# A change to a kernel

A Trainium2 kernel in Tile. Each change is traced through the code before it is run; then its result is given, and at the end why.

## The inputs

From the reference program:

~~~python
D_MODEL = 1024
BATCH = 1
SEQ = 2048
DEPTH = 1
MEM_LEN = 256
HEAD_DIM = 64
CHUNK = 128
A_GROUPS = 4
A_WIDTH = D_MODEL // 2
A_GROUP_W = A_WIDTH // A_GROUPS
SWA_HEADS = 4
SWA_KV_HEADS = 2
SWA_WIDTH = SWA_HEADS * HEAD_DIM
SWA_KV_WIDTH = SWA_KV_HEADS * HEAD_DIM
WINDOW = 128
MEM_HEADS = 4
MEM_WIDTH = MEM_HEADS * HEAD_DIM
MIX_WIDTH = A_WIDTH + SWA_WIDTH + MEM_WIDTH
IN_WIDTH = 2 * A_WIDTH + SWA_WIDTH + 2 * SWA_KV_WIDTH + MEM_WIDTH + MIX_WIDTH
N_BUCKETS = 32
MAX_DISTANCE = 128
EPS = 1e-6
NEG = -1e30
kernel_name = "hymba_gmlp_swa_sink_memxattn_layer"
_drawn_inputs = setup_inputs
def setup_inputs(seed: int = 0) -> dict:
    key = jax.random.key(seed)
    ks = jax.random.split(key, 16)
    f32 = jnp.float32
    x = jax.random.normal(ks[0], (BATCH, SEQ, D_MODEL), f32)
    mem = jax.random.normal(ks[1], (BATCH, MEM_LEN, D_MODEL), f32)
    pre_norm_g = 1.0 + 0.05 * jax.random.normal(ks[2], (DEPTH, D_MODEL), f32)
    post_norm_g = 1.0 + 0.05 * jax.random.normal(ks[3], (DEPTH, D_MODEL), f32)
    mem_norm_g = 1.0 + 0.05 * jax.random.normal(ks[4], (DEPTH, D_MODEL), f32)
    w_in = jax.random.normal(ks[5], (DEPTH, D_MODEL, IN_WIDTH), f32) * D_MODEL ** -0.5
    w_mem_kv = jax.random.normal(ks[6], (DEPTH, D_MODEL, 2 * MEM_WIDTH), f32) * D_MODEL ** -0.5
    v_norm_g = 1.0 + 0.05 * jax.random.normal(ks[7], (DEPTH, A_WIDTH), f32)
    v_norm_b = 0.02 * jax.random.normal(ks[8], (DEPTH, A_WIDTH), f32)
    w_spatial = jax.random.normal(ks[9], (DEPTH, A_GROUPS, CHUNK, CHUNK), f32) * CHUNK ** -0.5
    b_spatial = 1.0 + 0.1 * jax.random.normal(ks[10], (DEPTH, A_GROUPS, CHUNK), f32)
    attn_sinks = 0.5 * jax.random.normal(ks[11], (DEPTH, SWA_HEADS), f32)
    rel_bias = 0.5 * jax.random.normal(ks[12], (N_BUCKETS, SWA_HEADS), f32)
    w_out = jax.random.normal(ks[13], (DEPTH, MIX_WIDTH, D_MODEL), f32) * MIX_WIDTH ** -0.5
    return {"x": x, "mem": mem, "pre_norm_g": pre_norm_g, "post_norm_g": post_norm_g,
            "mem_norm_g": mem_norm_g, "w_in": w_in, "w_mem_kv": w_mem_kv,
            "v_norm_g": v_norm_g, "v_norm_b": v_norm_b, "w_spatial": w_spatial,
            "b_spatial": b_spatial, "attn_sinks": attn_sinks, "rel_bias": rel_bias,
            "w_out": w_out}
def setup_inputs(seed=0):
    import zlib
    import numpy as np
    out = dict(_drawn_inputs(seed))
    spreads = {}
    factors = {'mem_norm_g': 8.0,
     'v_norm_g': 16.544,
     'v_norm_b': 42.891,
     'attn_sinks': 64.0,
     'b_spatial': 5.411,
     'rel_bias': 8.0}
    for name, (base, spread) in spreads.items():
        noise = np.random.default_rng([zlib.crc32(name.encode()), seed]).standard_normal(out[name].shape)
        drawn = base * np.exp(spread * noise) if base else spread * noise
        out[name] = __import__('jax').numpy.asarray(drawn.astype(out[name].dtype))
    for name, factor in factors.items():
        out[name] = (out[name] * factor).astype(out[name].dtype)
    return out
~~~

## The kernel

This version passes the check below. Parts that the changes do not touch are left out, as marked.

~~~python
import math
from contextlib import ExitStack, contextmanager
import concourse.bass as bass
import concourse.tile as tile
from concourse import mybir
from concourse.masks import make_identity
from concourse._compat import with_exitstack
F32 = mybir.dt.float32
F32R = mybir.dt.float32r
AF = mybir.ActivationFunctionType
ALU = mybir.AluOpType
AX = mybir.AxisListType
P = 128
D = 1024
KC = D // P
SEQ = 2048
TS = 512
NT = SEQ // TS
MEM = 256
EPS = 1e-6
NEG = -1e30
GELU_A = 0.044715
GELU_C = math.sqrt(2.0 / math.pi)
SCRATCH = 1024
SCALE = 64 ** -0.5
U_V, U_SV, U_K, U_Q, U_MQ, U_Z, U_U, U_O, U_MK, U_MV = 0, 4, 5, 6, 8, 10, 18, 22, 30, 32
N_UNITS = 34
W_OPS = ("B11", "B21", "B22", "T1", "T2", "T3", "T4")
STORE_AFTER = 6
TURN_SLOT = 30
A_SLOTS0, A_SLOTS = (14, 5, 8, 13, 35, 8, 11), (7, 5, 8, 13, 27, 7, 11)
@with_exitstack
def kernel_body(
    ctx: ExitStack,
# ... lines 35 to 48 left out
):
    nc = tc.nc
    PSUM = bass.MemoryType.PSUM
    hp = ctx.enter_context(tc.tile_pool(name="hp", bufs=1))
    wp = ctx.enter_context(tc.tile_pool(name="wp", bufs=4))
    phase = ctx.enter_context(ExitStack())
    cp = phase.enter_context(tc.tile_pool(name="cp", bufs=1))
    sp = phase.enter_context(tc.tile_pool(name="sp", bufs=2))
    tiny = phase.enter_context(tc.tile_pool(name="tiny", bufs=2))
    ps_mm = ctx.enter_context(tc.tile_pool(name="ps_mm", bufs=4, space=PSUM))
    ps_t = ctx.enter_context(tc.tile_pool(name="ps_t", bufs=4, space=PSUM))
    dram = ctx.enter_context(tc.tile_pool(name="dram", bufs=1, space=bass.MemoryType.DRAM))
    ctx.enter_context(tc.manual_schedule(engines={mybir.EngineType.PE, mybir.EngineType.SP}))
    def f32(ap):
        return ap.bitcast(F32)
    def split(hi, lo, src, lo_engine=None):
        nc.scalar.copy(hi, src)
        (lo_engine or nc.vector).tensor_tensor(lo, src, f32(hi), ALU.subtract)
    order = []
    for t in range(NT):
        order += [(U_V + j, t) for j in range(4)] + [(U_SV, t), (U_K, t), (U_Q, t), (U_Q + 1, t)]
        order += [(U_MQ, t), (U_MQ + 1, t), (U_Z + 4, t), (U_Z + 5, t)]
        if t == 0:
            order += [(U_MK, t), (U_MK + 1, t), (U_MV, t), (U_MV + 1, t)]
        order += [(U_U, t), (U_Z, t), (U_U + 1, t), (U_Z + 1, t), (U_Z + 6, t), (U_Z + 7, t),
                  (U_U + 2, t), (U_Z + 2, t), (U_U + 3, t), (U_Z + 3, t)]
    order += [("T2", 0), ("T2", 1), ("T3", 0), ("T3", 1)]
    ready = {}
    split_d = dram.tile([U_O, P, 2, D], F32, name="split_d")
    stored_at = {u: 1 if u < U_SV else NT if u < U_MQ else 0 for u in range(U_O)}
    wo_d = {op: dram.tile([2, P, 2, D], F32, name=f"wo_{op}") for op in W_OPS}
    yd = dram.tile([NT, KC, P, TS], F32, name="yd")
    sums_d = {n: dram.tile([4, P, TS], F32, name=f"sd_{n}") for n in ("S1", "S4")}
    made, stores = set(), []
    def raw_tile(name, shape=(P, D)):
        return wp.tile(list(shape), F32, tag="wraw", name=name, bufs=3)
    def load_unit(i):
        u, t = order[i]
        if u in wo_d or t > stored_at.get(u, 0):
            return
        raws[i] = raw_tile(f"wraw_{t}_{u}")
        for c in (slice(0, 512), slice(512, D)) if i == 0 else (slice(0, D),):
            nc.sync.dma_start(raws[i][:, c], wst[u][:, c])
            yield
    def split_unit(i):
        u, t = order[i]
        w = wp.tile([P, 2, D], F32R, tag="whl", name=f"whl_{t}_{u}")
        ready[u, t] = w
        if i not in raws:
            nc.sync.dma_start(f32(w), wo_d[u][t] if u in wo_d else split_d[u])
            return
        raw = raws.pop(i)
        for c in (slice(0, 512), slice(512, D)) if i == 0 else (slice(0, D),):
            split(w[:, 0, c], w[:, 1, c], raw[:, c], nc.vector if (i % 3 == 2 and i > 14) or i == 0 else nc.gpsimd)
        if stored_at.get(u) == t:
            stores.append((i, u, w))
    raws, loaded, halved = {}, [0], [0]
    def weight_unit(u, t):
        i = order.index((u, t))
        while halved[0] < min(i + 4, len(order)):
            if loaded[0] == halved[0]:
                list(load_unit(loaded[0]))
                loaded[0] += 1
            split_unit(halved[0])
            halved[0] += 1
        while loaded[0] < min(i + 5, len(order)):
            list(load_unit(loaded[0]))
            loaded[0] += 1
        while stores and stores[0][0] <= i:
            _, v, w = stores.pop(0)
            nc.sync.dma_start(split_d[v], f32(w))
        return ready.pop((u, t))
    def rms_rstd(ss, n, eps, name, tag=""):
        c = ss.shape[-1]
        a = tiny.tile([P, c], F32, tag=f"rs_a{c}", name=f"rsa_{name}")
        nc.vector.tensor_scalar(a, ss, 1.0 / n, eps, ALU.mult, ALU.add)
        r = tiny.tile([P, c], F32, tag=f"rs_r{c}{tag}", name=f"rsr_{name}")
        nc.gpsimd.tensor_tensor(r, a, mhalf[:, :c], ALU.pow)
        return r
    hTs = [hp.tile([P, 2, KC, TS], F32R, name=f"hT{i}") for i in range(2)]
    ident = cp.tile([P, P], F32, name="ident")
    make_identity(nc, ident)
    turn = cp.tile([P, P], F32, name="turn")
    nc.gpsimd.memset(turn, 0.0)
    nc.gpsimd.affine_select(turn, turn, [[1, P]], ALU.not_equal, 1.0, base=1 - P, channel_multiplier=1)
    mhalf = tiny.tile([P, 4], F32, tag="mhalf", name="mhalf", bufs=1)
    nc.vector.memset(mhalf, -0.5)
    colt = tiny.tile([P, 24], F32, tag="colt", name="colt", bufs=1)
    nc.scalar.dma_start(colt, cols)
    rel_t = tiny.tile([33, 4], F32, tag="rel_t", name="rel_t", bufs=1)
    hot_t = sp.tile([33, 383], F32, tag="xk", name="hot_t", bufs=2)
    nc.scalar.dma_start(rel_t, rel)
    nc.scalar.dma_start(hot_t, hot)
    warm = ps_t.tile([P, P], F32, tag="t", name="warm")
    for _ in range(8):
        nc.tensor.matmul(warm, ident, ident, start=True, stop=True)
    g_pre, g_mem = colt[:, 0:8], colt[:, 8:16]
    def token_stats(t):
        ss = tiny.tile([P, 4], F32, tag="ss", name=f"ss_{t}")
        for i in range(4):
            if t > 0:
                xs = raw_tile(f"xs_{t}_{i}")
            elif i % 2 == 0:
                xp = sp.tile([P, 2, D], F32, tag="vhat", name=f"xp_{i}", bufs=1)
            if t == 0:
                xs = xp[:, i % 2, :]
            r0 = t * TS + i * P
            nc.sync.dma_start(xs, x[r0 : r0 + P, :])
            nc.scalar.activation(xs, xs, AF.Square, accum_out=ss[:, i : i + 1])
            if i < 3:
                yield
        yield rms_rstd(ss, D, EPS, f"x{t}", "x")
    def along(rstd, t):
        bc = ps_t.tile([P, TS], F32, tag="t", name=f"bc_{t}")
        for i in range(4):
            nc.tensor.matmul(bc[:, i * P : (i + 1) * P], rstd[:, i : i + 1].broadcast_to([P, P]),
                             ident, start=True, stop=True)
        bcs = sp.tile([P, TS], F32, tag="bcs", name=f"bcs_{t}", bufs=2)
        nc.vector.tensor_copy(bcs, bc)
        return bcs
    def split_h(xk, t, k, bcs):
        hT = hTs[t % 2]
        g = g_pre[:, k : k + 1]
        if bcs is None:
            nc.scalar.mul(hT[:, 0, k, :], xk, g)
            nc.vector.scalar_tensor_tensor(hT[:, 1, k, :], xk, g, f32(hT[:, 0, k, :]), ALU.mult, ALU.subtract)
        else:
            nc.vector.scalar_tensor_tensor(xk, xk, g, bcs, ALU.mult, ALU.mult)
            split(hT[:, 0, k, :], hT[:, 1, k, :], xk)
    def load_h(t, k, bcs):
        xk = sp.tile([P, TS], F32, tag="xk", name=f"xk_{t}_{k}", bufs=2)
        nc.sync.dma_start(xk, xT[t, k])
        split_h(xk, t, k, bcs)
    late = {}
    def group(w, t, tag, pool=None, slot=None, scaled=True):
        ps = (pool or ps_mm).tile([P, TS], F32, tag="t" if pool else "mm", name=f"g_{tag}")
        n = 0
        hT = hTs[t % 2]
        for k in range(KC):
            for wi, hi in ((0, 0), (0, 1), (1, 0)):
                nc.tensor.matmul(ps, w[:, wi, k * P : (k + 1) * P], hT[:, hi, k, :],
                                 start=(n == 0), stop=(n == 3 * KC - 1))
                n += 1
            if slot and k % 2 and k < KC - 1:
                slot(k // 2)
        if t == 0 and scaled:
            sc = sp.tile([P, TS], F32, tag="a", name=f"sc_{tag}", bufs=3)
            nc.vector.tensor_tensor(sc, ps, late["bcs"], ALU.mult)
            ps = sc
        return ps
    wsp = cp.tile([P, 4, P], F32, name="wsp")
    bsp_t = sp.tile([P, 512], F32, tag="xk", name="bsp_t", bufs=2)
    sink_bc = tiny.tile([P, 4], F32, tag="sink_bc", name="sink_bc", bufs=1)
    ones = cp.tile([P, P], F32, name="ones")
    addend = cp.tile([P, 4, P], F32, name="addend")
    g_v = tiny.tile([P, 4], F32, tag="g_v", name="g_v", bufs=1)
    bias = cp.tile([P, 4, 256], F32, name="bias")
    vec_d = dram.tile([4, 383], F32, name="vec_d")
    def load_constants():
        nc.sync.dma_start(wsp, wspT)
        nc.sync.dma_start(bsp_t, bsp.broadcast_to([P, 512]))
        nc.sync.dma_start(sink_bc, sinks.broadcast_to([P, 4]))
        nc.vector.memset(ones, 1.0)
        nc.vector.tensor_scalar(g_v, colt[:, 16:20], 0.25, None, ALU.mult)
        nc.gpsimd.affine_select(wsp, wsp, [[0, 4], [1, P]], ALU.is_ge, 0.0, base=0, channel_multiplier=-1)
    def bias_constants():
        ad = ps_t.tile([P, 4, P], F32, tag="t", name="ad")
        nc.tensor.matmul(ad, ones, wsp, start=True, stop=True)
        for g in range(4):
            nc.vector.scalar_tensor_tensor(addend[:, g, :], ad[:, g, :], colt[:, 20 + g : 21 + g],
                                           bsp_t[:, g * P : (g + 1) * P], ALU.mult, ALU.add)
        nc.vector.tensor_scalar(addend, addend, 0.25, None, ALU.mult)
    def bias_vector():
        bv = ps_t.tile([4, 383], F32, tag="t", name="bv")
        nc.tensor.matmul(bv, rel_t, hot_t, start=True, stop=True)
        bvs = sp.tile([4, 383], F32, tag="e", name="bvs", bufs=3)
        nc.scalar.copy(bvs, bv)
        nc.scalar.dma_start(vec_d, bvs)
    def bias_rows():
        src = bass.AP(tensor=vec_d.tensor, offset=vec_d.offset, ap=[[1, P], [383, 4], [1, 256]])
        late["rows"] = sp.tile([P, 4, 256], F32, tag="O", name="bias_rows", bufs=1)
        nc.sync.dma_start(late["rows"], src)
    def bias_turned():
        for i in range(2):
            hs = slice(2 * i, 2 * i + 2)
            bt = ps_t.tile([P, 2, 256], F32, tag="t", name=f"bt_{i}")
            nc.tensor.matmul(bt, turn, late["rows"][:, hs, :], start=True, stop=True)
            nc.scalar.copy(bias[:, hs, :], bt)
    MK = cp.tile([P, 4, 2, MEM], F32R, name="MK")
    MV = cp.tile([P, 2, 4, 2, 64], F32R, name="MV")
    def prep_memory():
        mts = []
        for i in range(2):
            mts.append(sp.tile([P, 4, MEM], F32, tag=f"S{2 + i}", name=f"mt_{i}", bufs=1))
            nc.sync.dma_start(mts[i], memT[:, 4 * i : 4 * i + 4, :])
        ssm = tiny.tile([P, 2], F32, tag="ssm", name="ssm", bufs=1)
# ... lines 245 to 257 left out
    def memory_along():
        bc = ps_t.tile([P, MEM], F32, tag="t", name="bc_mem")
        for i in range(2):
            nc.tensor.matmul(bc[:, i * P : (i + 1) * P], late["rstd_mem"][:, i : i + 1].broadcast_to([P, P]),
                             ident, start=True, stop=True)
        late["bcs_mem"] = sp.tile([P, MEM], F32, tag="oh", name="bcs_mem", bufs=1)
        nc.scalar.mul(late["bcs_mem"], bc, SCALE)
    def project_memory(mT, slot):
        for u in range(4):
            w = weight_unit((U_MK if u < 2 else U_MV) + u % 2, 0)
            ps = ps_mm.tile([P, MEM], F32, tag="mm", name=f"gm_{u}")
# ... lines 269 to 278 left out
            if u < 2:
                mks = sp.tile([P, MEM], F32, tag="e", name=f"mks_{u}", bufs=3)
# ... lines 281 to 286 left out
            else:
                mvs = sp.tile([P, MEM], F32, tag="e", name=f"mvs_{u}", bufs=3)
                nc.scalar.copy(mvs, ps)
                late[u] = mvs
    def turn_values(u):
        tp = ps_mm.tile([P, 2, 2, 64], F32, tag="mm", name=f"mvt_{u}")
        for i in range(2):
            nc.tensor.transpose(tp[:, i].rearrange("p a b -> p (a b)"), late[u][:, i * P : (i + 1) * P], ident)
        hs = slice(2 * (u - 2), 2 * (u - 2) + 2)
        for i in range(2):
            r, hi = late["rstd_mem"][:, i : i + 1], MV[:, i, hs, 0, :]
            nc.scalar.mul(hi, tp[:, i], r)
            nc.vector.scalar_tensor_tensor(MV[:, i, hs, 1, :], tp[:, i], r, f32(hi), ALU.mult, ALU.subtract)
    KK = cp.tile([P, 2, 2, P + TS], F32R, name="KK")
    SV = cp.tile([P, 5, 2, 2, 64], F32R, name="SV")
    def split_heads(ps, tag, shape_tag):
        S = sp.tile([P, 2, TS], F32R, tag=shape_tag, name=f"S_{tag}", bufs=1)
        for e in range(2):
            src = ps[64 * e : 64 * e + 64, :]
            nc.scalar.copy(S[0:64, e, :], src)
            nc.vector.tensor_tensor(S[64:128, e, :], src, f32(S[0:64, e, :]), ALU.subtract)
        return S
    def window_unit(t, c, S, O, done):
        tag = f"b{t}_{c}"
        first = t == 0 and c == 0
        scale = late["rstd_q"][:, c : c + 1] if t == 0 else SCALE
        Lc = sp.tile([P, 4, P + 4], F32, tag="L", name=f"Lc_{tag}", bufs=4)
        nm = tiny.tile([P, 4], F32, tag="nm4", name=f"nm_{tag}")
        den = tiny.tile([P, 4], F32, tag="den4", name=f"den_{tag}")
        nc.vector.tensor_copy(Lc[:, :, P], sink_bc)
        for kv in range(2):
            hs = slice(2 * kv, 2 * kv + 2)
            lg = ps_t.tile([P, 2, 256], F32, tag="t", name=f"l_{tag}_{kv}")
# ... lines 320 to 326 left out
            L = sp.tile([P, 2, 256], F32, tag="L", name=f"L_{tag}_{kv}", bufs=4)
# ... lines 328 to 336 left out
        tp = ps_t.tile([P, 4, P], F32, tag="t", name=f"tp_{tag}")
        for h in range(4):
            nc.tensor.transpose(tp[:, h, :], Lc[:, h, :P], ident)
        own = sp.tile([P, 2, 4, P], F32R, tag="pT", name=f"po_{tag}")
        split(own[:, 0], own[:, 1], tp)
        if not first:
            prev = sp.tile([P, 2, 4, P], F32R, tag="pT", name=f"pp_{tag}")
# ... lines 344 to 349 left out
        o = ps_t.tile([P, 2, 256], F32, tag="t", name=f"o_{tag}")
# ... lines 351 to 356 left out
        oh = sp.tile([64, 2, 256], F32, tag="oh", name=f"oh_{tag}", bufs=1)
# ... lines 358 to 362 left out
    def memory_unit(t, h, cc, S, O, done):
        tag = f"c{t}_{h}_{cc}"
        lg = ps_t.tile([P, 2, 256], F32, tag="t", name=f"l_{tag}")
# ... lines 366 to 370 left out
        p = sp.tile([P, 2, 256], F32, tag="L", name=f"L_{tag}", bufs=4)
        nm = tiny.tile([P, 2], F32, tag="nm", name=f"nm_{tag}", bufs=4)
        den = tiny.tile([P, 2], F32, tag="den", name=f"den_{tag}", bufs=4)
# ... lines 374 to 383 left out
        tp = ps_t.tile([P, 2, 256], F32, tag="t", name=f"tp_{tag}")
# ... lines 385 to 387 left out
        pT = sp.tile([P, 2, 2, 256], F32R, tag="pT", name=f"pT_{tag}")
        split(pT[:, 0], pT[:, 1], tp)
        yield
        o = ps_t.tile([P, 256], F32, tag="t", name=f"o_{tag}")
        for n, (s, j) in enumerate(((0, 0), (0, 1), (1, 0), (1, 1))):
            nc.tensor.matmul(o, MV[:, j, h].rearrange("p a b -> p (a b)"), pT[:, s, j, :], start=(n == 0), stop=(n == 3))
        oh = sp.tile([64, 256], F32, tag="oh", name=f"oh_{tag}", bufs=1)
        nc.scalar.copy(oh, o[64:128, :])
        r0 = 64 * (h % 2)
        nc.vector.tensor_tensor(O()[r0 : r0 + 64, h // 2, 2 * cc * P : 2 * (cc + 1) * P], o[0:64, :], oh, ALU.add)
        done()
    def gelu2(ps, tag, out_tag, bufs):
        e = sp.tile([P, TS], F32, tag="e", name=f"e_{tag}", bufs=3)
        nc.scalar.activation(e, ps, AF.Square, scale=math.sqrt(GELU_A))
        nc.vector.scalar_tensor_tensor(e, e, 1.0, ps, ALU.add, ALU.mult)
        nc.scalar.activation(e, e, AF.Tanh, scale=GELU_C)
        G = sp.tile([P, TS], F32, tag=out_tag, name=f"G_{tag}", bufs=bufs)
        nc.vector.scalar_tensor_tensor(G, e, 1.0, ps, ALU.add, ALU.mult)
        return G
    def silu2(ps, tag, out_tag, bufs):
        G = sp.tile([P, TS], F32, tag=out_tag, name=f"Z_{tag}", bufs=bufs)
        nc.scalar.activation(G, ps, AF.Tanh, scale=0.5)
        nc.vector.scalar_tensor_tensor(G, G, 1.0, ps, ALU.add, ALU.mult)
        return G
    tick, stores_due = [0], []
    def store_later(dst, src, slots=STORE_AFTER):
        stores_due.append((tick[0] + slots, dst, src))
    def flush_stores(everything=False):
        for s in [s for s in stores_due if everything or s[0] <= tick[0]]:
            stores_due.remove(s)
            nc.sync.dma_start(s[1], s[2])
    def minus(out, a, b):
        nc.vector.tensor_tensor(out, a, b, ALU.subtract)
    @contextmanager
    def behind():
        now = tc.cur_priority
        tc.cur_priority = now + 2000
        yield
        tc.cur_priority = now
    def weight_operands(j, place):
        r, n = {}, {}
        def load(block):
            r[block] = raw_tile(f"wo_{block}_{j}")
            nc.sync.dma_start(r[block], wst[U_O + {"11": 0, "21": 2, "12": 4, "22": 6}[block] + j])
        def operand(op, raw, half):
            i = n.setdefault(op, len(n) % 4)
            w = place[:, :, 2 * i : 2 * i + 2, :]
            with behind():
                split(w[:, 0, half], w[:, 1, half], r[raw][:, half * 512 : half * 512 + 512])
            if half:
                store_later(wo_d[op][j], f32(w).rearrange("p s k n -> p s (k n)"))
        def difference(new, a, b, at, half):
            c = slice(half * 512, half * 512 + 512)
            r[new] = r[at]
            with behind():
                minus(r[new][:, c], r[a][:, c], r[b][:, c])
        def halves(s, f, *args):
            return [(s + half, lambda half=half: f(*args, half)) for half in range(2)]
        yield 2, lambda: (load("11"), load("12"))
        yield from halves(6, operand, "B11", "11")
        yield from halves(9, difference, "T1", "12", "11", "11")
        yield 10, lambda: load("22")
        yield from halves(13, operand, "T1", "T1")
        yield from halves(16, difference, "T3", "22", "12", "12")
        yield from halves(19, operand, "B22", "22")
        yield from halves(22, operand, "T3", "T3")
        yield from halves(25, difference, "T2", "22", "T1", "22")
        yield 27, lambda: load("21")
        yield from halves(29, operand, "T2", "T2")
        yield from halves(32, operand, "B21", "21")
        yield from halves(35, difference, "T4", "21", "T2", "21")
        yield from halves(38, operand, "T4", "T4")
    def first_sums(place):
        def some(k, s):
            r = {}
            def load(block):
                r[block] = raw_tile(f"ya_{block}_{k}", (P, 2, TS))
                t, k0 = int(block[0]) - 1, 4 * (int(block[1]) - 1) + k
                nc.sync.dma_start(r[block], yd[t, k0 : k0 + 2].rearrange("k p n -> p k n"))
            def out(name, src):
                store_later(sums_d[name][k : k + 2].rearrange("k p n -> p k n"), src)
            def operand(i, block, half):
                with behind():
                    split(place[:, 0, 4 * i + k + half, :], place[:, 1, 4 * i + k + half, :], r[block][:, half])
            def combine(into, a, b, op, half):
                with behind():
                    nc.vector.tensor_tensor(r[into][:, half], r[a][:, half], r[b][:, half], op)
            def halves(s, f, *args):
                return [(s + half, lambda half=half: f(*args, half)) for half in range(2)]
            yield s, lambda: [load(b) for b in ("11", "21", "22")]
            yield from halves(s + 4, combine, "21", "11", "21", ALU.subtract)
            yield from halves(s + 6, operand, 1, "21")
            yield from halves(s + 8, combine, "22", "22", "21", ALU.subtract)
            yield from halves(s + 10, operand, 0, "22")
            yield s + 11, lambda: load("12")
            yield from halves(s + 12, combine, "11", "22", "11", ALU.add)
            yield s + 14, lambda: out("S1", r["11"])
            yield from halves(s + 16, combine, "12", "12", "22", ALU.subtract)
            yield s + 18, lambda: out("S4", r["12"])
        yield from some(0, 4)
        yield from some(2, 31)
    for t in range(NT):
        hT = hTs[t % 2]
        vps = [ps_mm.tile([P, TS], F32, tag="mm", name=f"v_{t}_{i}") for i in range(4)]
        if t == 0:
            xj = []
            for j in range(4):
                xj.append(sp.tile([P, 2, TS], F32, tag=f"S{j}", name=f"xj_{j}", bufs=1))
                for n, _ in enumerate(load_unit(j)):
                    ks = slice(n, n + 1) if j == 0 else slice(0, 2)
                    nc.sync.dma_start(xj[j][:, ks], xT[t, 2 * j : 2 * j + 2][ks].rearrange("k p n -> p k n"))
            loaded[0] = 4
            stats = token_stats(t)
            next(stats)
            next(stats)
        for j in range(4):
            if t == 0:
                for kk in range(2):
                    split_h(xj[j][:, kk, :], t, 2 * j + kk, None)
            w = weight_unit(U_V + j, t)
            if t == 0 and j in (1, 2):
                late["rstd"] = next(stats)
            passes = [(hi, wi, kk) for hi, wi in ((0, 0), (1, 0), (0, 1)) for kk in range(2)]
            if t == 0 and j == 0:
                passes.sort(key=lambda p: p[2])
            by_bank = j == 3 or (j == 0 and t > 0)
            steps = [(i, *s) for i in range(4) for s in passes] if by_bank else [(i, *s) for s in passes for i in range(4)]
            for i, hi, wi, kk in steps:
                nc.tensor.matmul(vps[i], hT[:, hi, 2 * j + kk, i * P : (i + 1) * P],
                                 w[:, wi, kk * 512 : (kk + 1) * 512],
                                 start=(j == 0 and (hi, wi, kk) == passes[0]),
                                 stop=(j == 3 and (hi, wi, kk) == passes[-1]))
            tick[0] += 4
            flush_stores()
            if t == 0 and j == 0:
                bias_vector()
            if t == 0 and j == 1:
                bias_rows()
            if t == 0 and j == 3:
                load_constants()
                prep = prep_memory()
                next(prep)
        vhat = sp.tile([P, 4, 4, P], F32, tag="vhat", name=f"vhat_{t}", bufs=1)
        for i in range(4):
            v = vps[i]
            if t == 0:
                v = sp.tile([P, TS], F32, tag="a", name=f"sc_v{i}", bufs=3)
                nc.scalar.activation(v, vps[i], AF.Copy, scale=late["rstd"][:, i : i + 1])
            G = gelu2(v, f"v{t}_{i}", "G", 2)
            st = tiny.tile([P, 4, 6], F32, tag="st", name=f"st_{t}_{i}")
            mv = tiny.tile([P, 4, 2], F32, tag="mv", name=f"mv_{t}_{i}")
            for g in range(4):
                nc.vector.bn_stats(st[:, g, :], G[:, g * P : (g + 1) * P])
            for g in range(4):
                nc.vector.bn_aggr(mv[:, g, :], st[:, g, :])
            rv = rms_rstd(mv[:, :, 1], 1, 4 * EPS, f"v{t}_{i}")
            nb = tiny.tile([P, 4], F32, tag="nb", name=f"nb_{t}_{i}")
            nc.vector.scalar_tensor_tensor(nb, mv[:, :, 0], -1.0, rv, ALU.mult, ALU.mult)
            for g in range(4):
                nc.scalar.activation(vhat[:, i, g, :], G[:, g * P : (g + 1) * P], AF.Identity,
                                     bias=nb[:, g : g + 1], scale=rv[:, g : g + 1])
        if t == 0:
            zero = sp.tile([P, 256], F32, tag="oh", name="zero", bufs=1)
# ... lines 551 to 553 left out
        else:
            nc.vector.tensor_copy(KK[:, :, :, 0:P], f32(KK[:, :, :, TS : TS + P]))
            nc.gpsimd.tensor_copy(SV[:, 0], f32(SV[:, 4]))
        def rstd_along(i):
            if t == 0 and i == 2:
                late["bcs"] = along(late["rstd"], t)
                late["rstd_q"] = tiny.tile([P, 4], F32, tag="rstd_q", name="rstd_q", bufs=1)
                nc.vector.tensor_scalar(late["rstd_q"], late["rstd"], SCALE, None, ALU.mult)
        svs = group(weight_unit(U_SV, t), t, f"sv{t}", ps_t, rstd_along)
        if t > 0:
            ps, svs = svs, sp.tile([P, TS], F32, tag="e", name=f"svs_{t}", bufs=3)
            nc.scalar.copy(svs, ps)
        ps = group(weight_unit(U_K, t), t, f"k{t}", ps_t)
        for kv in range(2):
            src = ps[64 * kv : 64 * kv + 64, :]
            split(KK[0:64, kv, 0, P:], KK[0:64, kv, 1, P:], src)
            nc.scalar.copy(KK[64:128, kv, :, P:], f32(KK[0:64, kv, :, P:]))
        def values(i):
            if i == 0:
                tp = ps_t.tile([P, 4, 2, 64], F32, tag="t", name=f"svt_{t}")
                for c in range(4):
                    nc.tensor.transpose(tp[:, c].rearrange("p a b -> p (a b)"), svs[:, c * P : (c + 1) * P], ident)
                split(SV[:, 1:5, :, 0, :], SV[:, 1:5, :, 1, :], tp)
        q0 = group(weight_unit(U_Q, t), t, f"q{t}_0", slot=values, scaled=False)
        SB, SC, O, ZB = [split_heads(q0, f"q{t}_0", "S0")], [], {}, {}
        if t == 0:
            bias_constants()
            bias_turned()
        def out_tile(name):
            if name not in O:
                O[name] = sp.tile([P, 2, TS], F32, tag="O", name=f"O{name}_{t}", bufs=1)
            return O[name]
        def finish(name, k, z):
            for i in range(2):
                nc.vector.scalar_tensor_tensor(ZB[z + i], O[name][:, i, :], 0.5, ZB[z + i], ALU.mult, ALU.mult)
                store_later(yd[t, k + i], ZB[z + i])
        def unit(n):
            if n < 4:
                return window_unit(t, n, SB, out_tile("B"), (lambda: finish("B", 4, 0)) if n == 3 else (lambda: None))
            h, cc = divmod(n - 4, 2)
            return memory_unit(t, h, cc, SC[h // 2], lambda: out_tile("C"),
                               (lambda: finish("C", 6, 2)) if n == 11 else (lambda: None))
        stages = {}
        for n in range(12):
            aw, dw, bw, cw, am, bm, cm = A_SLOTS if t else A_SLOTS0
            a, b, c = (aw + dw * n, bw, cw) if n < 4 else (am + 3 * (n - 4), bm, cm)
            for d, stage in ((0, 2), (b, 1), (c, 0)):
                stages.setdefault(a + d, []).append((stage, n))
        running = {}
        at = [0]
        n_slots = 60 if t else 68
        jobs = {}
        if t + 1 < NT:
            def stats_next():
                late["next"] = next(gen)
            def along_next():
                late["bcs_next"] = along(late["next"], t + 1)
            gen = token_stats(t + 1)
            s_stats, s_along, step = (n_slots - 25, n_slots - 15, 1.6) if t else (n_slots - 20, n_slots - 10, 1)
            for i in range(4):
                jobs.setdefault(s_stats + 2 * i, []).append(stats_next)
            jobs.setdefault(s_along, []).append(along_next)
            for k in range(KC):
                jobs.setdefault(s_along + 1 + int(step * k), []).append(lambda k=k: load_h(t + 1, k, late["bcs_next"]))
        if t:
            for s, job in first_sums(hTs[0]) if t == NT - 1 else weight_operands(t - 1, hTs[1 - t % 2]):
                jobs.setdefault(s, []).append(job)
        def slot(_=None):
            tick[0] += 1
            flush_stores()
            for job in jobs.pop(at[0], []):
                job()
            for stage, n in sorted(stages.pop(at[0], [])):
                if stage == 2:
                    running[n] = unit(n)
                next(running[n], None)
            if t == 0 and at[0] == TURN_SLOT:
                turn_values(3)
            at[0] += 1
        def slotted(u, tag, scaled=True):
            ps = group(weight_unit(u, t), t, tag, slot=slot, scaled=scaled)
            return ps
        SB.append(split_heads(slotted(U_Q + 1, f"q{t}_1", False), f"q{t}_1", "S1"))
        slot()
        for i in range(2):
            if t == 0:
                late["mT"] = next(prep)
            SC.append(split_heads(slotted(U_MQ + i, f"mq{t}_{i}", False), f"mq{t}_{i}", f"S{2 + i}"))
            slot()
        def gate_bc(i):
            ps = slotted(U_Z + 4 + i, f"z{t}_{4 + i}")
            ZB[i] = silu2(ps, f"z{t}_{4 + i}", "ZB", 2)
            slot()
        def gate_a(g):
            U = gelu2(slotted(U_U + g, f"u{t}_{g}"), f"u{t}_{g}", "G", 2)
            pg = ps_t.tile([P, 4, P], F32, tag="t", name=f"sg_{t}_{g}")
            for i in range(4):
                nc.tensor.matmul(pg[:, i, :], vhat[:, i, g, :], wsp[:, g, :], start=True, stop=True)
            a = sp.tile([P, 4, P], F32, tag="a", name=f"a_{t}_{g}", bufs=3)
# ... lines 653 to 657 left out
            Z = silu2(slotted(U_Z + g, f"z{t}_{g}"), f"z{t}_{g}", "G", 2)
# ... lines 659 to 673 left out
    def place(i, half):
        return hTs[i][:, :, 4 * half : 4 * half + 4, :]
    def load_operand(op, i, half):
        for j in range(2):
            nc.sync.dma_start(f32(hTs[i][:, :, 4 * half + 2 * j : 4 * half + 2 * j + 2, :]),
                              wo_d[op][j].rearrange("p s (k n) -> p s k n", k=2))
        return place(i, half)
# ... lines 681 to 683 left out
    B11 = load_operand("B11", 1, 0)
    flush_stores(True)
    phase.close()
    p2 = ctx.enter_context(tc.tile_pool(name="p2", bufs=1))
    tiny2 = ctx.enter_context(tc.tile_pool(name="tiny2", bufs=2))
    gpost_bc = p2.tile([P, D], F32, name="gpost_bc")
    mhalf2 = tiny2.tile([P, 4], F32, tag="mhalf2", name="mhalf2", bufs=1)
    nc.vector.memset(mhalf2, -0.5)
    def rows(w):
        return lambda s, k: w[:, s, k, :]
    def pieces(ws):
        return lambda s, k: ws[k // 2][:, s, (k % 2) * 512 : (k % 2) * 512 + 512]
    ctx.enter_context(tc.manual_schedule(engines={getattr(mybir.EngineType, e) for e in ("PE", "SP", "DVE", "Activation", "Pool")}))
    lo, hi = slice(0, 512), slice(512, D)
    yraw, yops, held = {}, {}, {}
    def load_y(n, p):
        a = p2.tile([P, 4, TS], F32, tag=f"y{PLACES[p][n]}", name=f"y{n}_{p}")
        src = sums_d[n] if n in sums_d else yd[2 * p + int(n[0]) - 1, 4 * (int(n[1]) - 1) : 4 * int(n[1])]
        nc.sync.dma_start(a, src.rearrange("k p n -> p k n"))
        yraw[n, p] = a
    PLACES = ({"11": 0, "12": 1, "S1": 2, "22": 3, "S4": 4}, {"11": 0, "22": 1, "21": 2, "12": 3, "S2": 4})
    def combine(new, a, op, b, p, half, into=None):
        ks = slice(2 * half, 2 * half + 2)
        if (new, p) not in yraw:
            yraw[new, p] = yraw[into, p] if into else p2.tile([P, 4, TS], F32, tag=f"y{PLACES[p][new]}", name=f"y{new}_{p}")
        nc.vector.tensor_tensor(yraw[new, p][:, ks], yraw[a, p][:, ks], yraw[b, p][:, ks], op)
    def rounded(name, p, half):
        if half == 0:
            yops[name, p] = p2.tile([P, 2, 4, TS], F32R, tag="yop", name=f"yop_{name}_{p}", bufs=2)
        ks = slice(2 * half, 2 * half + 2)
        nc.scalar.copy(yops[name, p][:, 0, ks], yraw[name, p][:, ks])
    def rest(name, p, half):
        ks = slice(2 * half, 2 * half + 2)
        w = yops[name, p]
        nc.vector.tensor_tensor(w[:, 1, ks], yraw[name, p][:, ks], f32(w[:, 0, ks]), ALU.subtract)
    def squares(o, c, ss, col):
        junk = p2.tile([P, 512], F32, tag="junk", name="junk")
        nc.scalar.activation(junk, o[:, c], AF.Square, accum_out=ss[:, col : col + 1])
    def times_g(o, c):
        nc.vector.tensor_tensor(o[:, c], o[:, c], gpost_bc[:, c], ALU.mult)
    n_xr = [0]
    def residual_load(t, m):
        if n_xr[0] % 4 == 3:
            xr = p2.tile([P, D], F32, tag="xr", name=f"xr_{t}_{m}")
        else:
            xr = raw_tile(f"xr_{t}_{m}")
        n_xr[0] += 1
        nc.sync.dma_start(xr, x[t * TS + m * P : t * TS + (m + 1) * P, :])
        held["xr", t, m] = xr
    def row_scale(ss, t, m):
        a = tiny2.tile([P, 1], F32, tag="a1", name=f"a1_{t}_{m}", bufs=4)
        nc.vector.tensor_scalar(a, ss[:, 0:1], 1.0 / D, EPS, ALU.mult, ALU.add)
        nc.vector.scalar_tensor_tensor(a, ss[:, 1:2], 1.0 / D, a, ALU.mult, ALU.add)
        r = tiny2.tile([P, 1], F32, tag="r1", name=f"r1_{t}_{m}", bufs=4)
        nc.gpsimd.tensor_tensor(r, a, mhalf2[:, 0:1], ALU.pow)
        held["r", t, m] = r
    def rows_end(o, t, m, c=slice(0, D)):
        xr = held["xr", t, m]
        nc.vector.scalar_tensor_tensor(o[:, c], o[:, c], held["r", t, m], xr[:, c], ALU.mult, ALU.add)
    def rows_out(o, t, m, c=slice(0, D), queue=None):
        (queue or nc.sync).dma_start(out[t * TS + m * P : t * TS + (m + 1) * P, c], o[:, c])
    work = {}
    def at(step, f, *args):
        work.setdefault(step, []).append((f, args))
    A, B = {}, {"B11": rows(B11), "T2": pieces(T2), "T3": pieces(T3)}
    def weights(op, i, half):
        B[op] = rows(load_operand(op, i, half))
    at(0, weights, "B21", 1, 1)
    for n in ("11", "12"):
        at(0, load_y, n, 0)
    at(0, lambda: nc.sync.dma_start(gpost_bc, gpost.broadcast_to([P, D])))
    at(0, load_y, "S1", 0)
    at(7, weights, "T1", 0, 0)
    at(8, load_y, "22", 0)
    at(8, weights, "T4", 0, 1)
    at(11, weights, "B22", 1, 0)
    at(12, load_y, "S4", 0)
    at(12, load_y, "11", 1)
    at(13, load_y, "22", 1)
    at(15, load_y, "21", 1)
    at(19, load_y, "12", 1)
    at(27, weights, "B11", 1, 0)
    at(39, weights, "B22", 1, 0)
    for i in range(4):
        at((4, 6, 7, 9)[i], rounded, ("11", "12")[i // 2], 0, i % 2)
# ... lines 769 to 775 left out
    for half in range(2):
        at(17 + half, combine, "S3", "11", ALU.subtract, "21", 1, half, "21")
        at(22 + half, combine, "S2", "22", ALU.subtract, "S3", 1, half)
        for name, s in (("S2", 24), ("S3", 28), ("11", 32), ("12", 36)):
            at(s + half, rounded, name, 1, half)
            at(s + half, rest, name, 1, half)
        at(34 + half, combine, "S1", "S2", ALU.add, "11", 1, half, "S3")
        at(42 + half, combine, "S4", "12", ALU.subtract, "S2", 1, half, "12")
    osa, osb, ssa, ssb = ([[None] * 4, [None] * 4] for _ in range(4))
    def end_of(rows_of, ss_of, p, t, m, s):
        at(s, lambda: rows_end(rows_of[p][m], t, m))
        at(s + 1, lambda: rows_out(rows_of[p][m], t, m))
    for m in range(4):
        for p in range(2):
            for t, s in ((2 * p + 1, 19 + m), (2 * p, (26 if p == 0 else 23) + m)):
                at(28 * p + s, residual_load, t, m)
            end_of(osb, ssb, p, 2 * p + 1, m, 28 * p + (26 if p == 0 else 22) + m)
        end_of(osa, ssa, 0, 0, m, (30, 31, 32, 33)[m])
        if m < 2:
            end_of(osa, ssa, 1, 2, m, 28 + 26 + m)
    def do_work(step, now):
        for f, args in work.pop(step, []):
            if (f is rounded) == now:
                f(*args)
            else:
                work.setdefault(step, []).append((f, args))
    def product(a, w, banks, first):
        for m in range(4):
            n = 0
            for k in range(4):
                for s, v in ((0, 0), (0, 1), (1, 0)):
                    nc.tensor.matmul(banks[m], a(s, k)[:, m * P : (m + 1) * P], w(v, k),
                                     start=first and n == 0, stop=n == 11, skip_group_check=not first)
                    n += 1
            yield m
    def y_rows(name, p):
        if p == 0 and name in ("S2", "S3"):
            return rows(place(0, 0 if name == "S2" else 1))
        return rows(yops[name, p])
    step = 0
    for p in range(2):
        ta, tb = 2 * p, 2 * p + 1
        oa = osa[p] = [p2.tile([P, D], F32, tag=f"oa{m}", name=f"oa{m}_{p}") for m in range(4)]
        ob = osb[p] = [p2.tile([P, D], F32, tag=f"ob{m}", name=f"ob{m}_{p}") for m in range(4)]
        sa = ssa[p] = [tiny2.tile([P, 2], F32, tag=f"ssa{m}", name=f"ssa{m}_{p}") for m in range(4)]
        sb = ssb[p] = [tiny2.tile([P, 2], F32, tag=f"ssb{m}", name=f"ssb{m}_{p}") for m in range(4)]
        p6 = [o[:, lo] for o in ob]
        X = Y = Z = None
        for name, w in (("S2", "T2"), ("S3", "T3"), ("11", "B11"), ("12", "B21"), ("S1", "T1"), ("22", "T4"), ("S4", "B22")):
            first = name in ("S2", "11", "S1", "22")
            if name in ("S2", "22"):
                X = [ps_t.tile([P, 512], F32, tag="t", name=f"X{m}_{p}_{name}") for m in range(4)]
            if name in ("11", "S1"):
                Y = [ps_mm.tile([P, 512], F32, tag="mm", name=f"Y{m}_{p}_{name}") for m in range(4)]
            banks = X if name in ("S2", "S3", "22") else Y
            for m in product(y_rows(name, p), B[w], banks, first):
# ... lines 832 to 839 left out
                elif name == "S3":
                    nc.scalar.copy(ob[m][:, hi], c)
                    do_work(step, True)
                elif name == "11":
                    do_work(step, True)
                    nc.vector.tensor_tensor(oa[m][:, hi], c, p6[m], ALU.add)
                    nc.vector.tensor_tensor(ob[m][:, lo], c, ob[m][:, hi], ALU.add)
                elif name == "12":
                    nc.scalar.copy(oa[m][:, lo], c)
                    do_work(step, True)
                    squares(oa[m], lo, sa[m], 0)
                else:
                    o, cs, ss, into = {"S1": (ob[m], hi, sb[m], lo), "22": (ob[m], lo, sb[m], lo),
                                       "S4": (oa[m], hi, sa[m], hi)}[name]
                    do_work(step, True)
                    nc.vector.tensor_tensor(o[:, cs], c, o[:, into], ALU.add)
                    squares(o, cs, ss, int(cs is hi))
                do_work(step, False)
                if name == "12":
                    times_g(oa[m], lo)
                elif name in ("S1", "22", "S4"):
                    if name == "22":
                        row_scale(sb[m], tb, m)
                    elif name == "S4":
                        row_scale(sa[m], ta, m)
                    times_g(o, cs)
                step += 1
    rows_end(osa[1][2], 2, 2)
    rows_out(osa[1][2], 2, 2)
    for c, q in ((lo, nc.sync), (hi, nc.scalar)):
        rows_end(osa[1][3], 2, 3, c)
        rows_out(osa[1][3], 2, 3, c, q)
    for s in sorted(work):
        do_work(s, False)
_ORDER = ["x", "xT", "mem", "memT", "wst", "cols", "gpost", "wspT", "bsp", "sinks", "rel", "hot"]
def _bucket_pattern():
# ... lines 876 to 886 left out
    hot[n_buckets, ~valid] = NEG
    return hot
def kernel(**inputs):
    import numpy as np
    import concourse.bacc as bacc
    from concourse.bass_utils import run_bass_kernel_spmd
    a = {k: np.asarray(v) for k, v in inputs.items()}
    x = a["x"][0]
    mem = a["mem"][0]
    w_in, w_mem, w_out = a["w_in"][0], a["w_mem_kv"][0], a["w_out"][0]
    def by_rows(w):
        return w.reshape(KC, P, w.shape[1]).transpose(1, 0, 2)
    def channels(w, c0):
        return by_rows(w[:, c0 : c0 + P]).reshape(P, D)
    def row_pairs(w, c0, j):
        return by_rows(w[:, c0 : c0 + 512])[:, 2 * j : 2 * j + 2].reshape(P, D)
# ... lines 903 to 908 left out
    def column(v):
        return v.reshape(-1, P).T
# ... lines 911 to 927 left out
    args = [nc.dram_tensor(n, v.shape, mybir.dt.from_np(v.dtype), kind="ExternalInput").ap()
            for n, v in arrays.items()]
    args.append(nc.dram_tensor("out", (SEQ, D), F32, kind="ExternalOutput").ap())
# ... lines 931 to 935 left out
~~~

## The check

Each version is built for the chip and then run in the instruction-level simulator with its race detector on. The run must end, and the outputs must be finite and agree with the reference within bounds. A version can fail by a data race, a semaphore race, a deadlock, NaN or inf, wrong values, a read of memory that it has not written, or a refusal by the build. The simulator fills memory that was never written with NaN and refuses most reads of bytes that still belong to an earlier tile. Tile gives a tile its slot at its first write; tiles of one tag take their slots in the order in which the code first writes them, while other ready work may be reordered; a deadlock over slots is found when the kernel is built.

## Change 1, to the kernel above

~~~diff
--- before.py
+++ after.py
@@ -28,7 +28,7 @@
 W_OPS = ("B11", "B21", "B22", "T1", "T2", "T3", "T4")
 STORE_AFTER = 6
 TURN_SLOT = 30
-A_SLOTS0, A_SLOTS = (14, 5, 8, 13, 35, 8, 11), (7, 5, 8, 13, 27, 7, 11)
+A_SLOTS0, A_SLOTS = (14, 5, 8, 13, 35, 7, 11), (7, 5, 8, 13, 27, 7, 11)
 @with_exitstack
 def kernel_body(
     ctx: ExitStack,
@@ -75,7 +75,7 @@
     order += [("T2", 0), ("T2", 1), ("T3", 0), ("T3", 1)]
     ready = {}
     split_d = dram.tile([U_O, P, 2, D], F32, name="split_d")
-    stored_at = {u: 1 if u < U_SV else NT if u < U_MQ else 0 for u in range(U_O)}
+    stored_at = {u: 1 if u < U_SV else 2 if u < U_MQ else 0 for u in range(U_O)}
     wo_d = {op: dram.tile([2, P, 2, D], F32, name=f"wo_{op}") for op in W_OPS}
     yd = dram.tile([NT, KC, P, TS], F32, name="yd")
     sums_d = {n: dram.tile([4, P, TS], F32, name=f"sd_{n}") for n in ("S1", "S4")}
@@ -145,15 +145,23 @@
     g_pre, g_mem = colt[:, 0:8], colt[:, 8:16]
     def token_stats(t):
         ss = tiny.tile([P, 4], F32, tag="ss", name=f"ss_{t}")
+        if t > 0:
+            parts = tiny.tile([P, 2, 4], F32, tag="ss2", name=f"ss2_{t}")
+            for i in range(4):
+                for c in range(2):
+                    xs = sp.tile([P, TS], F32, tag="xk", name=f"xs_{t}_{i}_{c}", bufs=2)
+                    nc.sync.dma_start(xs, x[t * TS + i * P : t * TS + (i + 1) * P, c * 512 : c * 512 + 512])
+                    nc.scalar.activation(xs, xs, AF.Square, accum_out=parts[:, c, i : i + 1])
+                    if i < 3 or c == 0:
+                        yield
+            nc.vector.tensor_tensor(ss, parts[:, 0], parts[:, 1], ALU.add)
+            yield rms_rstd(ss, D, EPS, f"x{t}", "x")
+            return
         for i in range(4):
-            if t > 0:
-                xs = raw_tile(f"xs_{t}_{i}")
-            elif i % 2 == 0:
+            if i % 2 == 0:
                 xp = sp.tile([P, 2, D], F32, tag="vhat", name=f"xp_{i}", bufs=1)
-            if t == 0:
-                xs = xp[:, i % 2, :]
-            r0 = t * TS + i * P
-            nc.sync.dma_start(xs, x[r0 : r0 + P, :])
+            xs = xp[:, i % 2, :]
+            nc.sync.dma_start(xs, x[i * P : (i + 1) * P, :])
             nc.scalar.activation(xs, xs, AF.Square, accum_out=ss[:, i : i + 1])
             if i < 3:
                 yield
@@ -465,7 +473,7 @@
                 t, k0 = int(block[0]) - 1, 4 * (int(block[1]) - 1) + k
                 nc.sync.dma_start(r[block], yd[t, k0 : k0 + 2].rearrange("k p n -> p k n"))
             def out(name, src):
-                store_later(sums_d[name][k : k + 2].rearrange("k p n -> p k n"), src)
+                store_later(sums_d[name][k : k + 2].rearrange("k p n -> p k n"), src, 4)
             def operand(i, block, half):
                 with behind():
                     split(place[:, 0, 4 * i + k + half, :], place[:, 1, 4 * i + k + half, :], r[block][:, half])
@@ -484,10 +492,33 @@
             yield s + 14, lambda: out("S1", r["11"])
             yield from halves(s + 16, combine, "12", "12", "22", ALU.subtract)
             yield s + 18, lambda: out("S4", r["12"])
-        yield from some(0, 4)
-        yield from some(2, 31)
+        yield from some(0, -26)
+        yield from some(2, -6)
     for t in range(NT):
         hT = hTs[t % 2]
+        n_slots = 60 if t else 68
+        jobs = {}
+        if t + 1 < NT:
+            def stats_next():
+                late["next"] = next(gen)
+            def along_next():
+                late["bcs_next"] = along(late["next"], t + 1)
+            gen = token_stats(t + 1)
+            s_stats, s_along, step = (n_slots - 33, n_slots - 15, 1.6) if t else (n_slots - 28, n_slots - 10, 1)
+            for i in range(8):
+                jobs.setdefault(s_stats + 2 * i, []).append(stats_next)
+            jobs.setdefault(s_along, []).append(along_next)
+            for k in range(KC):
+                jobs.setdefault(s_along + 1 + int(step * k), []).append(lambda k=k: load_h(t + 1, k, late["bcs_next"]))
+        if t:
+            for s, job in first_sums(hTs[0]) if t == NT - 1 else weight_operands(t - 1, hTs[1 - t % 2]):
+                jobs.setdefault(s, []).append(job)
+        def run_jobs(first, last):
+            for s in range(first, last):
+                for job in jobs.pop(s, []):
+                    job()
+            tick[0] += 4
+            flush_stores()
         vps = [ps_mm.tile([P, TS], F32, tag="mm", name=f"v_{t}_{i}") for i in range(4)]
         if t == 0:
             xj = []
@@ -517,8 +548,7 @@
                                  w[:, wi, kk * 512 : (kk + 1) * 512],
                                  start=(j == 0 and (hi, wi, kk) == passes[0]),
                                  stop=(j == 3 and (hi, wi, kk) == passes[-1]))
-            tick[0] += 4
-            flush_stores()
+            run_jobs(4 * j - 28, 4 * j - 24)
             if t == 0 and j == 0:
                 bias_vector()
             if t == 0 and j == 1:
@@ -563,19 +593,22 @@
         if t > 0:
             ps, svs = svs, sp.tile([P, TS], F32, tag="e", name=f"svs_{t}", bufs=3)
             nc.scalar.copy(svs, ps)
+        run_jobs(-12, -8)
         ps = group(weight_unit(U_K, t), t, f"k{t}", ps_t)
         for kv in range(2):
             src = ps[64 * kv : 64 * kv + 64, :]
             split(KK[0:64, kv, 0, P:], KK[0:64, kv, 1, P:], src)
             nc.scalar.copy(KK[64:128, kv, :, P:], f32(KK[0:64, kv, :, P:]))
+        run_jobs(-8, -4)
         def values(i):
-            if i == 0:
+            if i == (t == 0):
                 tp = ps_t.tile([P, 4, 2, 64], F32, tag="t", name=f"svt_{t}")
                 for c in range(4):
                     nc.tensor.transpose(tp[:, c].rearrange("p a b -> p (a b)"), svs[:, c * P : (c + 1) * P], ident)
                 split(SV[:, 1:5, :, 0, :], SV[:, 1:5, :, 1, :], tp)
         q0 = group(weight_unit(U_Q, t), t, f"q{t}_0", slot=values, scaled=False)
         SB, SC, O, ZB = [split_heads(q0, f"q{t}_0", "S0")], [], {}, {}
+        run_jobs(-4, 0)
         if t == 0:
             bias_constants()
             bias_turned()
@@ -601,23 +634,6 @@
                 stages.setdefault(a + d, []).append((stage, n))
         running = {}
         at = [0]
-        n_slots = 60 if t else 68
-        jobs = {}
-        if t + 1 < NT:
-            def stats_next():
-                late["next"] = next(gen)
-            def along_next():
-                late["bcs_next"] = along(late["next"], t + 1)
-            gen = token_stats(t + 1)
-            s_stats, s_along, step = (n_slots - 25, n_slots - 15, 1.6) if t else (n_slots - 20, n_slots - 10, 1)
-            for i in range(4):
-                jobs.setdefault(s_stats + 2 * i, []).append(stats_next)
-            jobs.setdefault(s_along, []).append(along_next)
-            for k in range(KC):
-                jobs.setdefault(s_along + 1 + int(step * k), []).append(lambda k=k: load_h(t + 1, k, late["bcs_next"]))
-        if t:
-            for s, job in first_sums(hTs[0]) if t == NT - 1 else weight_operands(t - 1, hTs[1 - t % 2]):
-                jobs.setdefault(s, []).append(job)
         def slot(_=None):
             tick[0] += 1
             flush_stores()
@@ -739,9 +755,10 @@
         held["r", t, m] = r
     def rows_end(o, t, m, c=slice(0, D)):
         xr = held["xr", t, m]
-        nc.vector.scalar_tensor_tensor(o[:, c], o[:, c], held["r", t, m], xr[:, c], ALU.mult, ALU.add)
-    def rows_out(o, t, m, c=slice(0, D), queue=None):
-        (queue or nc.sync).dma_start(out[t * TS + m * P : t * TS + (m + 1) * P, c], o[:, c])
+        held["out", t, m] = into = xr if t < 2 else o
+        nc.vector.scalar_tensor_tensor(into[:, c], o[:, c], held["r", t, m], xr[:, c], ALU.mult, ALU.add)
+    def rows_out(t, m, c=slice(0, D), queue=None):
+        (queue or nc.sync).dma_start(out[t * TS + m * P : t * TS + (m + 1) * P, c], held["out", t, m][:, c])
     work = {}
     def at(step, f, *args):
         work.setdefault(step, []).append((f, args))
@@ -762,7 +779,7 @@
     at(13, load_y, "22", 1)
     at(15, load_y, "21", 1)
     at(19, load_y, "12", 1)
-    at(27, weights, "B11", 1, 0)
+    at(29, weights, "B11", 1, 0)
     at(39, weights, "B22", 1, 0)
     for i in range(4):
         at((4, 6, 7, 9)[i], rounded, ("11", "12")[i // 2], 0, i % 2)
@@ -784,15 +801,17 @@
     osa, osb, ssa, ssb = ([[None] * 4, [None] * 4] for _ in range(4))
     def end_of(rows_of, ss_of, p, t, m, s):
         at(s, lambda: rows_end(rows_of[p][m], t, m))
-        at(s + 1, lambda: rows_out(rows_of[p][m], t, m))
+        at(s + 1, lambda: rows_out(t, m))
     for m in range(4):
-        for p in range(2):
-            for t, s in ((2 * p + 1, 19 + m), (2 * p, (26 if p == 0 else 23) + m)):
-                at(28 * p + s, residual_load, t, m)
-            end_of(osb, ssb, p, 2 * p + 1, m, 28 * p + (26 if p == 0 else 22) + m)
-        end_of(osa, ssa, 0, 0, m, (30, 31, 32, 33)[m])
+        at(19 + m, residual_load, 1, m)
+        end_of(osb, ssb, 0, 1, m, 26 + m)
+        at(30 + m, residual_load, 0, m)
+        end_of(osa, ssa, 0, 0, m, (34, 35, 38, 39)[m])
+        at(47 + m, residual_load, 3, m)
+        end_of(osb, ssb, 1, 3, m, 50 + m)
+        at(51 + m, residual_load, 2, m)
         if m < 2:
-            end_of(osa, ssa, 1, 2, m, 28 + 26 + m)
+            end_of(osa, ssa, 1, 2, m, 54 + m)
     def do_work(step, now):
         for f, args in work.pop(step, []):
             if (f is rounded) == now:
@@ -865,10 +884,10 @@
                     times_g(o, cs)
                 step += 1
     rows_end(osa[1][2], 2, 2)
-    rows_out(osa[1][2], 2, 2)
+    rows_out(2, 2)
     for c, q in ((lo, nc.sync), (hi, nc.scalar)):
         rows_end(osa[1][3], 2, 3, c)
-        rows_out(osa[1][3], 2, 3, c, q)
+        rows_out(2, 3, c, q)
     for s in sorted(work):
         do_work(s, False)
 _ORDER = ["x", "xT", "mem", "memT", "wst", "cols", "gpost", "wspT", "bsp", "sinks", "rel", "hot"]
~~~

### Trace

1. Hunks in order.
 - `A_SLOTS0`: middle stage offset of the t=0 memory units goes from 8 to 7; affects the order of `ps_t`, `L` and `pT` tiles.
 - `stored_at`: units 4..7 go from NT=4 to 2; affects `split_d[4..7]` and tag `wraw`.
 - `token_stats`: for t>0, half-row tiles of tag `xk` replace raw tiles; new tile `ss2` [P,2,4].
 - `out` in `first_sums`: store delay goes from 6 to 4 ticks.
 - `some`: starts go from 4 and 31 to -26 and -6.
 - `jobs` is built at the head of the t loop; new `run_jobs`; eight statistics jobs.
 - `run_jobs` calls after each V unit and after SV, K and Q; `values` moves to i=1 at t=0.
 - `rows_end` writes into `xr` for t<2; `rows_out` reads `held["out",...]`.
 - Second-phase steps: `B11` reload at 29, new residual and end steps.

2. `A_SLOTS0`. Memory units start at 35+3m, with later stages at 42+3m and 46+3m. The last is 35+21+11=67, inside 68 slots. `turn_values(3)` runs at slot 30, before any stage that needs `MV`. Three units separate start from middle stage, under the four `L` buffers. The body of `memory_unit` is partly left out. The printed lines show no conflict.

3. `stored_at`. For units 4..7, t=0, 1 and 2 load raw, and at t=2 `stores.append((i, u, w))` runs. `weight_unit(U_SV, 2)` issues `dma_start(split_d[v], f32(w))`. At t=3 `load_unit` returns because 3 > 2, and `split_unit` reads `split_d[u]`, written a whole t earlier in the traced order. The shape [P,2,D] matches `w`. So no t=3 unit needs a raw tile.

4. `token_stats`. Does the yield count match eight jobs? Pieces (0,0)..(3,0) yield seven times; after (3,1) the reciprocal root is yielded, the eighth. All eight `parts` columns are written before the add. At t=0 the jobs run in slots 40..54 with `s_along` 58; for t=1, 2 in 27..41 with `s_along` 45. Tag `xk` has two buffers: `hot_t` is read by the `bias_vector` matmul and `bsp_t` by `bias_constants`, both traced before slot 40. Each piece is read by one activation, so the rotation always frees. The count agrees.

5. Job coverage. The V calls cover -28..-13 in blocks of four. The later calls cover -12..-9, -8..-5 and -4..-1, so no negative job is skipped. `weight_operands` starts at 2 and stays in the slots. Its last store is due at slot 39+6=45, flushed before `load_h` rewrites that `hTs` half from slot 46.

6. `first_sums` at t=3: sources and destination. `yd[0]` and `yd[1]` were stored during t=0, 1 and the flushes of t=2. `place` is `hTs[0]`, whose t=2 readers were all traced before; t=3 computes from `hTs[1]`. Tile orders the overlap.

7. `some(0, -26)`: raw slots. `raw_tile` has `bufs=3`. By hand:
 - -26: load 11, 21, 22; all three slots taken.
 - -22, -21: 21 = 11-21.
 - -20, -19: operand from 21.
 - -18, -17: 22 = 22-21, the last read of 21.
 - -16, -15: operand from 22.
 - -15: load 12, which takes 21's slot.
 - -14, -13: 11 = 22+11.
 - -12: `out("S1", r["11"])`.
 - -10, -9: 12 = 12-22, the last read of 22.
 - -8: `out("S4", r["12"])`.

 Through -9 the supply suffices: 12 waits only for work traced earlier.

8. When are the two stores issued? `out` calls `store_later(..., src, 4)`, due at tick T+4, and no DMA is issued there. `run_jobs` first runs every job of its range, then does `tick[0] += 4` and `flush_stores()`. The S1 store (job -12) goes out at the end of `run_jobs(-12, -8)`, which frees block 11 before the next range. The S4 store (job -8) goes out only at the end of `run_jobs(-8, -4)`.

9. What else lies in -8..-5? `some(2, -6)` begins with `yield s, lambda: [load(b) for b in ("11", "21", "22")]`, that is job -6. It runs after job -8 has queued the S4 store and before that call's flush. Nothing between calls `flush_stores`; the only other caller in the loop is `slot`, and K's `group` is given no slot.

10. Slots at job -6. Holder: `ya_12_0`, result S4, still to be read by its store. Free after finished work: the slots of `ya_11_0` and `ya_22_0`. Requests: `ya_11_2`, `ya_21_2`, `ya_22_2`. Two get slots; the third needs the slot of `ya_12_0`. Could another slot exist? Tag `wraw` has three, and step 3 shows that t=3 weights hold none, so the demand is exactly four against three.

11. Can the S4 store go ahead of the third load? Both are on `nc.sync`, and SP is in `manual_schedule(engines={PE, SP})`, so its instructions keep the order written. SP order is load 11, load 21, load 22, then the S4 store from the flush. Load 22 waits for the release of `ya_12_0`; the release waits for the S4 store; the store sits behind load 22 on the same queue. This is a cycle that no other engine can break. Before the change S4 was queued at slot 22, flushed at 28, and the second round loaded at 31, so the store preceded the load.

12. Does the shorter delay help? Even at single-slot grain, -8+4=-4 is later than -6, so neither rule places the store first.

13. Second phase, briefly. Residual loads at 19..22 for t=1 are sent at 27..30, and t=0 loads at 30..33 follow those sends; the fourth of each four uses tag `xr`. t=0 rows are sent at 35, 36, 39, 40, before the t=3 loads at 47. t=2 loads at 51+m follow the reads at 50+m. `held["out",...]` is set by `rows_end` one step before `rows_out`. `B11` is reloaded at 29, after S4's B22 products in 24..27, and is first used for p=1 from 36. No fault there.

14. Weighing. The only fault found is the wait cycle at t=3 between the third `load` of job -6 and the S4 store queued at job -8. It depends on program order and three buffers, not on timing. Slot deadlocks are found at build, so it should be met before any value is computed. Forecast: the build is expected to stop with a deadlock over tag `wraw`.

Verdict before the run: it deadlocks (chance of passing: 4 in 100).

### Result

The version deadlocked.

~~~text
DeadlockException: Deadlock detected!
Tile ya_22_2_5037 (needed by I-5038, InstDMACopy from kernel.py::474) is waiting for a slot of tag 'wraw' of pool 'wp' (bufs=3); all of that tag's slots are held by ya_11_2_5033, ya_12_0_4857, ya_21_2_5035.
If the tiles on a line above must be live at the same time, raise bufs= for their tag or give some of them another tag.
  line 950, in kernel: with tile.TileContext(nc, schedule_with_timeline_sim=True) as tc:
~~~

## Trying a fix

Steps 10 and 11: `ya_22_2`, third load of job -6, needs the `wraw` slot of `ya_12_0`, whose S4 store is queued behind it; start -4 follows that flush. The same slip: `oa2` and `oa3`, rewritten at 38 and 39 before `rows_end` reads them; use 36 and 37.

~~~diff
--- before.py
+++ after.py
@@ -494,5 +494,5 @@
             yield s + 18, lambda: out("S4", r["12"])
         yield from some(0, -26)
-        yield from some(2, -6)
+        yield from some(2, -4)
     for t in range(NT):
         hT = hTs[t % 2]
@@ -807,5 +807,5 @@
         end_of(osb, ssb, 0, 1, m, 26 + m)
         at(30 + m, residual_load, 0, m)
-        end_of(osa, ssa, 0, 0, m, (34, 35, 38, 39)[m])
+        end_of(osa, ssa, 0, 0, m, (34, 35, 36, 37)[m])
         at(47 + m, residual_load, 3, m)
         end_of(osb, ssb, 1, 3, m, 50 + m)
~~~

The flush ending `run_jobs(-8, -4)` now sends S4 before the three loads. The second round's last store is due at slot 18, well inside 60. The old `oa` rows are read at 34 to 37, before their rewrites at 36 to 39, and after their residual loads at 30 to 33. What remains is risk in left-out lines or in other moved tiles that the first deadlock hid. Chance of passing: 82 in 100.

The patched version passed the check.

The pass confirms that the two hunks together remove the reported cycle; they were not run apart, so the `rows_end` hunk is not proven necessary, and the patched version was not run on a chip. The patch cures the fault. It gives up two job numbers of the second round's lead and, for t=0, the later `rows_end` steps of m=2 and m=3. Flushing between jobs in `run_jobs` would not be enough with the start at -6. The S4 store is queued at job -8 with a delay of 4, so even a tick counted for each job makes it due at -4, after the loads of job -6.

## Why change 1 failed

A tile's slot is released after its last access, and a deferred store becomes that access only where `flush_stores()` issues it. SP keeps the written order under `tc.manual_schedule`, so the issue must come before any load that needs the slot. Before the change S4 was flushed at slot 28 and the next loads came at 31.

The same rule holds on DVE for the `oa` rows: a read of the old tile must be written ahead of the first write of its successor. Steps 30 to 33 gave that before the change.

On a chip. The build stops while the instructions are being ordered, so no program exists and nothing reaches a chip.

The trace in hindsight. Steps 8 to 11 decided it, and they hold: four tiles against three slots, with the releasing store behind the third load on SP.

Step 13 is false where it says "t=0 loads at 30..33 follow those sends". At step 30, `residual_load` for t=0, m=0 is appended in the m=0 trip, ahead of `rows_out(1, 3)` appended in the m=3 trip, so that load precedes that send. It needs a raw slot, and t=1, m=3 uses tag `xr`, so no cycle follows from that order.

Step 13's "No fault there" is false as well. At p=1 the name "11" runs in steps 36 to 39, and `nc.vector.tensor_tensor(oa[m][:, hi], c, p6[m], ALU.add)` is issued before `do_work(step, False)`. In the failing version `rows_end` for t=0, m=2 and m=3 stands at steps 38 and 39, so it reads the p=0 tile of its tag after the p=1 tile has been written in the code. `p2` has `bufs=1` and DVE is under `manual_schedule` there, so by the code each write waits for a read behind it on its own queue. The message does not report this second cycle.

Step 2 rested on the partly left-out `memory_unit`. The failing version settles the `wraw` cycle alone, since its second phase was not run. The patched version passed with the t=0 reads at 34 to 37, so no run shows what 38 and 39 would have done.

To carry over. When jobs with deferred stores are regrouped into ranges that flush only at their end, check on a manually ordered queue that each store releasing a slot is issued before any load that needs that slot; count the live tiles against `bufs`. When a read is moved to a later step, check in the same way that it still stands before the write that reuses its slot.
